# A change to a kernel

A Trainium2 kernel in raw Bass. Each change is traced through the code before it is run; then its result is given, and at the end why.

## The inputs

From the reference program:

~~~python
D_MODEL = 2048
BATCH = 1
SEQ = 256
DEPTH = 1
DEC_BATCH = 8
DEC_SEQ = 8
PAST_LEN = 2048
PAGE_SIZE = 128
N_META = 16
MIX_WIDTH = D_MODEL
GLA_WIDTH = MIX_WIDTH // 2
GLA_HEADS = 4
GLA_DV = GLA_WIDTH // GLA_HEADS
GLA_DK = GLA_DV // 2
GLA_KEY_WIDTH = GLA_HEADS * GLA_DK
GLA_RANK = 16
GLA_GATE_NORM = 16.0
GLA_CHUNK = 64
S5_WIDTH = MIX_WIDTH - GLA_WIDTH
S5_GROUP = 16
S5_GROUPS = S5_WIDTH // S5_GROUP
S5_STATE = 64
N_GROUPS = 4
EXPERTS_PER_GROUP = 8
N_EXPERTS = N_GROUPS * EXPERTS_PER_GROUP
EXPERT_HIDDEN = D_MODEL // 4
TOP_K = 2
EXPERT_BLOCK = 128
EPS = 1e-6
IN_COLS = 2 * GLA_KEY_WIDTH + 2 * GLA_WIDTH + GLA_RANK + S5_WIDTH
kernel_name = 'hymba_gla_s5_hmoe_step'
~~~

The reference program's inputs, by name, type and shape:

~~~text
x_prompt: float32 [1, 256, 2048]
x_sample: float32 [8, 8, 2048]
state_gla: float32 [1, 8, 4, 128, 256]
state_s5_re: float32 [1, 8, 64, 64]
state_s5_im: float32 [1, 8, 64, 64]
meta: float32 [16, 2048]
g_mix: float32 [1, 2048]
w_in: float32 [1, 2048, 4112]
w_gk2: float32 [1, 16, 512]
b_gk: float32 [1, 512]
g_gla: float32 [1, 4, 256]
lam_re: float32 [1, 64, 64]
lam_im: float32 [1, 64, 64]
log_dt: float32 [1, 64]
s5_b_re: float32 [1, 64, 64, 16]
s5_b_im: float32 [1, 64, 64, 16]
s5_c_re: float32 [1, 64, 16, 64]
s5_c_im: float32 [1, 64, 16, 64]
d_skip: float32 [1, 64, 16]
w_glu: float32 [1, 1024, 1024]
b_glu: float32 [1, 1024]
w_out: float32 [1, 2048, 2048]
g_ffn: float32 [1, 2048]
w_rg: float32 [1, 2048, 4]
b_rg: float32 [1, 4]
w_re: float32 [1, 4, 2048, 8]
b_re: float32 [1, 4, 8]
w_gate: float32 [1, 32, 2048, 512]
w_up: float32 [1, 32, 2048, 512]
w_down: float32 [1, 32, 512, 2048]
g_final: float32 [2048]
~~~

## The kernel

This version passes the check below. Parts that the changes do not touch are left out, as marked.

~~~python
import math
from contextlib import ExitStack
import concourse.bass as bass
from concourse import mybir
F32 = mybir.dt.float32
I32 = mybir.dt.int32
U32 = mybir.dt.uint32
BF16 = mybir.dt.bfloat16
ALU = mybir.AluOpType
ACT = mybir.ActivationFunctionType
AX = mybir.AxisListType
D = 2048
KT = D // 128
N_META, SEQ, NSEQ, DSEQ = 16, 256, 8, 8
NPRE = N_META + SEQ
NS = NSEQ * DSEQ
T = NPRE + NS
TO = SEQ + NS
# ... lines 19 to 26 left out
NCS = NS // CL
NCH = NCP + NCS
SPC = CL // DSEQ
NG, EPG, NE, HID = 4, 8, 32, 512
CAP = 32
EPR = 4
SLOTS = EPR * CAP
# ... lines 34 to 40 stand in the diff
MAGIC = 1.5 * 2.0 ** 23
TWO_PI_1 = 6.28125
TWO_PI_2 = 0.0019350051879882812
TWO_PI_3 = 2.0 * math.pi - TWO_PI_1 - TWO_PI_2
BIG = 3.0e38
NO_ROW = 4096
# ... lines 47 to 67 left out
    def sync(self):
        if self.n:
            self.eng.wait_ge(self.sem, self.n)
class Region:
    def __init__(self, arena, start, size):
        self.arena, self.at, self.end = arena, start, start + size
    def take(self, *shape, parts=128):
        n = int(math.prod(shape))
        a = self.arena[0:parts, self.at:self.at + n]
        self.at += n
        assert self.at <= self.end, (self.at, self.end)
        if len(shape) == 1:
            return a
        names = "abcd"[:len(shape)]
        return a.rearrange(f"p ({' '.join(names)}) -> p {' '.join(names)}", **dict(zip(names[1:], shape[1:])))
def bc(ap, axis, n):
    shape = list(ap.shape)
    assert shape[axis] == 1
    shape[axis] = n
    return ap.broadcast_to(shape)
def build(nc, A):
    ctx = ExitStack()
    with ctx:
        def sem(name):
            return ctx.enter_context(nc.semaphore(name))
        arena = ctx.enter_context(nc.sbuf_tensor("arena", [128, ARENA], F32))
        ps = ctx.enter_context(nc.psum_tensor("ps", [128, 8, 512], F32))
        SIZE_A, SIZE_B, SIZE_C, SIZE_D = 24576, 8192, 5120, 12288
        at_b = SIZE_A
        at_c = at_b + SIZE_B
        at_d = at_c + SIZE_C
        at_x = at_d + SIZE_D
        ra = Region(arena, 0, SIZE_A)
        E = ra.take(2, 2, 4 * T)
        E = [E[:, b].rearrange("p r (j t) -> p r j t", j=4) for b in range(2)]
        at_xn = ra.at
        xnT = ra.take(KT, T)
        at_u = ra.at
# ... lines 106 to 108 left out
        at_v = ra.at
        vT = ra.take(2, NCH, H * CL)
        rT = ra.take(8, TO)
        aT = ra.take(T, parts=RANK)
        at_g = ra.at
        bG = ra.take(NCH, H, CL)
        wgk = ra.take(H * DK, parts=RANK)
        wa = ra.take(KT, RANK)
        gmask32 = ra.take(384)
        glu_t = [Region(arena, ra.at - 384, 384).take(TO), Region(arena, at_g - T, T).take(TO)]
        xr = arena[0:XT_ROWS, at_v:at_v + 3 * D].rearrange("p (t d) -> p t d", t=3)
        r = Region(arena, at_g, NCH * H * CL)
        h0 = r.take(2, NSEQ, NJ)
        ah0 = r.take(2, NJ, NSEQ)
        r = Region(arena, 0, at_xn)
        sstate = [r.take(SPC, H, DV), Region(arena, at_xn, 4096).take(SPC, H, DV)]
# ... lines 125 to 129 left out
        o_all = Region(arena, at_u, 2688).take(NCH - 1, DV)
        r = Region(arena, 0, SIZE_A)
        wpiece = [r.take(2048) for _ in range(12)]
        ring = [arena[:, at_b + 4096 * i:at_b + 4096 * (i + 1)] for i in range(2)]
        r = Region(arena, at_b, SIZE_B)
        Psel = r.take(3, SLOTS)
        slot = r.take(SLOTS)
        destf = r.take(3, 2)
# ... lines 138 to 144 stand in the diff
        ssq, slotq = r.take(4), r.take(1)
        fold2, x4h = r.take(2, CAP), r.take(EPR)
        r = Region(arena, at_b + D, SIZE_B - D)
        xT = r.take(KT, SLOTS)
        GUs = r.take(HID)
        Hs = r.take(4, CAP)
        HT = r.take(4, CAP)
        xrow = r.take(D)
        rt = Region(arena, at_b + SIZE_B - 1024, 1024)
        mixT = Region(arena, at_c, SIZE_C).take(16, TO)
        hnT = Region(arena, at_c, SIZE_C).take(KT, TO)
        r = Region(arena, at_c, SIZE_C)
        Os = r.take(D)
        slotB, ewtB = r.take(2, TO), r.take(2, TO)
        Wh, Wsel = r.take(2, TO), r.take(TO)
        diag = Region(arena, at_c, D).take(3, 4, 128)
        r = Region(arena, at_c, 8 * TO)
# ... lines 162 to 165 left out
        r = Region(arena, at_c + 8 * TO, 8 * TO)
        Bt = r.take(2, NJ, 16)
        At = r.take(2, NJ, 17)
        r = Region(arena, at_c + 8 * TO, 512)
# ... lines 170 to 172 left out
        r = Region(arena, at_d, SIZE_D)
        eb = r.take(NCH, H, CL)
        en = r.take(NCH, H, CL)
        at_z = r.at
        zT = r.take(8, TO)
        at_S = r.at
        S = r.take(H, DV)
        BT = r.take(2, 8, 128)
        CT = r.take(2, 8, 128)
        at_m = r.at
# ... lines 183 to 187 left out
        pad = Region(arena, at_z, 2560).take(2, 8, 128)
        c_ld = Region(arena, at_S, 1024).take(2, 8, P)
        r = Region(arena, at_d, 2816)
        P1, P2 = r.take(2, T), r.take(2, T)
        Gs = [r.take(2, T), r.take(2, T)]
        ets = Region(arena, at_d, 1344).take(4, 17, 16)
        hrow = Region(arena, at_d, 6144).take(3, D)
        hn = Region(arena, at_d + 6144, 6144).take(3, D)
        r = Region(arena, at_x, ARENA - at_x)
        ident = r.take(128)
# ... lines 198 to 200 left out
        gmix = r.take(KT)
        warm = r.take(1, parts=1)
        at_vec = r.at
        ggla, dsk, bgk, bglu = r.take(8), r.take(8), r.take(H), r.take(8)
        vecs = arena[:, at_vec:at_vec + 28]
        at_x2 = r.at
        Q1 = [r.take(2, T), r.take(2, T)]
        Q2 = r.take(2, T)
        dec = [r.take(T), r.take(T)]
        r = Region(arena, at_x2, 2688)
        Kexp = r.take(H * SPC, 128)
        Vn = [r.take(DV) for _ in range(2)]
        gffn = Region(arena, at_x2, 2688).take(D)
# ... lines 214 to 222 stand in the diff
        ewt = r.take(3, 2)
        slotp = r.take(1)
        slotpi = r.take(1).bitcast(I32)
        ovexp = r.take(EPR * NOP).bitcast(I32)
        novf = r.take(1).bitcast(I32)
        ssum = r.take(16)
        tri, ones = r.take(128), r.take(128)
        iota32 = r.take(NE)
# ... lines 231 to 239 stand in the diff
        tri16, ones16 = r.take(64).bitcast(BF16), r.take(64).bitcast(BF16)
        x4, x1 = r.take(3, NG), r.take(3, 1)
        u2 = [r.take(3, 2) for _ in range(6)]
        u1 = [r.take(3, 1) for _ in range(6)]
        cnt, ov, ovc, t32 = r.take(NE), r.take(NE), r.take(NE), [r.take(NE), r.take(NE)]
        novb = r.take(NE)
        logT = Region(arena, at_b + D, 2 * TO).take(2, TO, parts=NL)
        ovcmp = r.take(EPR * NOP, NE)
        ovf = r.take(EPR * NOP)
        hjunk = Region(arena, at_d + 6144 + 1024, 256).take(256)
        xss = Region(arena, at_g + 1024, 16).take(2, 3)
# ... lines 251 to 316 left out
        ffn_loaded = sem("ffn_loaded")
        wr_ready = sem("wr_ready")
# ... lines 319 to 323 left out
        logits_done = sem("logits_done")
# ... lines 325 to 333 left out
        p_step, p_half = sem("p_step"), sem("p_half")
        p_ready = sem("p_ready")
        x_turned = sem("x_turned")
        hn_stored = sem("hn_stored")
        xrow_cleared = sem("xrow_cleared")
        rows_named, row_known, rows_loaded = sem("rows_named"), sem("row_known"), sem("rows_loaded")
# ... lines 340 to 358 left out
        gfinX_loaded = sem("gfinX_loaded")
# ... lines 360 to 376 left out
        TR = [128, 128, 64]
        BU = [(2, 3), (5, 6)]
        (LR, LI, LDT, DT, X, TH, N_, R_, T1, T2, CARG, MAG, SI, CO, ABR, ABI, DEN, RDEN, FR, FI) = range(20)
# ... lines 380 to 385 left out
        hn_rows = nc.dram_tensor("hn_rows", (TO, D), F32, kind="Internal").ap()
# ... lines 387 to 392 left out
        def _(sp):
# ... lines 394 to 413 left out
            sp.dma_start(ldt_ld, A["log_dt"][0].rearrange("(j g) -> j g", g=2)).then_inc(ldt_loaded, 16)
            for r_, name in enumerate(("lam_re", "lam_im")):
                sp.dma_start(lam_ld[:, r_, :], A[name][0].rearrange("(j g) p -> j (g p)", g=2)).then_inc(lam_loaded, 16)
            sp.dma_start(xr[0:N_META, 0, :], A["meta"]).then_inc(x_loaded[0], 16)
# ... lines 418 to 433 left out
            sp.dma_start(wgk, A["w_gk2"][0]).then_inc(small_loaded, 16)
# ... lines 435 to 447 left out
            def expert_weights(e, first, pieces):
                for j in pieces[::2]:
# ... lines 450 to 455 left out
                    if first is not None:
                        sp.wait_ge(weights_used, 12 * first + (used - 12))
# ... lines 458 to 461 left out
            sp.dma_start(A["new_gla_prompt"][0, 0].rearrange("h k v -> k h v"), S).then_inc(s_stored, 16)
# ... lines 463 to 485 left out
            for t in range(3):
                sp.wait_ge(fin_ready, t + 1)
                sp.dma_start(outs[t], hn[0:TR[t], t, :]).then_inc(y_stored, 16)
            sp.wait_ge(y_scattered, 32)
        @block.gpsimd
        def _(pool):
# ... lines 492 to 500 left out
            keep(ident, [[1, 128]], 0, -1).then_inc(ident_made, 1)
# ... lines 502 to 633 left out
            e2 = [(pr(T1), pr(T2)), (pr(X), pr(TH))]
            st.sync()
            st(gp.tensor_copy(Bt[:, 0, :, 1:2], e[0].unsqueeze(2)))
            st(gp.tensor_copy(Bt[:, 1, :, 1:2], e[1].unsqueeze(2)))
            for lvl, (tab, w) in enumerate([(Bt, 2), (Bt, 4), (Bt, 8), (At, 1), (At, 2), (At, 4), (At, 8), (At, 16)]):
                n = e2[lvl % 2]
                cmul(tuple(x.unsqueeze(2) for x in n), tuple(x.unsqueeze(2) for x in e), e, 1)
# ... lines 641 to 662 left out
            for r_, name in enumerate(("re", "im")):
                pool.dma_start(A[f"new_s5_{name}_prompt"].rearrange("l b (j g) p -> (l b j) (g p)", g=2),
                               hlT[0:NJ, 3 * r_, :]).then_inc(stores, 16)
                dst = A[f"new_s5_{name}_sample"].rearrange("l b (j g) p -> (l b j) (g p)", g=2)
# ... lines 667 to 671 left out
            pool.dma_start(hrow[:, 0, :], A["x_prompt"][0, 0:128, :]).then_inc(res_loaded, 16)
            pool.dma_start(hrow[:, 1, :], A["x_prompt"][0, 128:256, :]).then_inc(res_loaded, 16)
            pool.dma_start(hrow[0:NS, 2, :], A["x_sample"].rearrange("b t d -> (b t) d")).then_inc(res_loaded, 16)
            pool.wait_ge(stores, 6 * 16)
            pool.dma_start(gffn, A["g_ffn"].broadcast_to([128, D])).then_inc(ffn_loaded, 16)
# ... lines 677 to 695 stand in the diff
            st(gp.iota(toki, pattern=[[-128, 3]], base=NO_ROW, channel_multiplier=-1))
            st.sync()
            st(gp.affine_select(out=tri, in_=tri, compare_op=ALU.is_ge, fill=0.0, base=-1, pattern=[[1, 128]],
                                channel_multiplier=-1))
# ... lines 700 to 705 stand in the diff
            st.sync()
            pool.sem_inc(rconst, 1)
            for x in range(2):
                st(gp.tensor_tensor(fold2[:, x], ident[:, 2 * CAP * x:2 * CAP * x + CAP],
                                    ident[:, 2 * CAP * x + CAP:2 * CAP * x + 2 * CAP], ALU.add))
            st(gp.tensor_copy(slotL.rearrange("p (x s) -> p x s", x=4), bc(sloti[:, SLOTS - CAP:SLOTS].unsqueeze(1), 1, 4)))
            st(gp.tensor_scalar(slotq, slotp, float(SLOTS * (NROUND - 1)), None, ALU.add))
            st(gp.tensor_tensor(x4h, hmask, iota32[:, 0:EPR], ALU.mult))
            st.sync()
            st(gp.tensor_scalar(slotL, slotL, float(SLOTS * (NROUND - 1)), None, ALU.add))
            st(gp.tensor_tensor(fold.rearrange("p (x s) -> p x s", x=4), bc(fold2[:, 0:1], 1, 4), bc(fold2[:, 1:2], 1, 4),
# ... lines 717 to 721 left out
            pool.sem_inc(rconst, 1)
            for t in range(3):
                pool.wait_ge(hn_ready, t + 1)
                pool.dma_start(hn_rows[128 * t:128 * t + TR[t], :], hn[0:TR[t], t, :]).then_inc(hn_stored, 16)
            pool.dma_start(gfin, A["g_final"].rearrange("(a d) -> a d", a=1).broadcast_to([128, D])).then_inc(gfin_loaded, 16)
# ... lines 727 to 738 stand in the diff
                                        bounds_check=TO - 1, oob_is_err=False).then_inc(rows_loaded, 16)
            pool.wait_ge(rows_ready, 2)
            pool.wait_ge(y_stored, 48)
            pool.wait_ge(yq_final, 1)
            pool.indirect_dma_start(out=A["y_prompt"].rearrange("b t (x d) -> (b t x) d", x=4),
                                    out_offset=bass.IndirectOffsetOnAxis(ap=row_p, axis=0), in_=yq, in_offset=None,
                                    bounds_check=4 * SEQ - 1, oob_is_err=False).then_inc(y_scattered, 16)
            pool.indirect_dma_start(out=A["y_sample"].rearrange("b t (x d) -> (b t x) d", x=4),
                                    out_offset=bass.IndirectOffsetOnAxis(ap=row_s, axis=0), in_=yq, in_offset=None,
                                    bounds_check=4 * NS - 1, oob_is_err=False).then_inc(y_scattered, 16)
        @block.scalar
        def _(act):
            sc = nc.scalar
            st = Steps(act, act_steps)
            act.dma_start(gmix, A["g_mix"][0].rearrange("(p k) -> p k", k=KT)).then_inc(gmix_loaded, 16)
            act.dma_start(vec_ld[0:8], A["g_gla"][0].rearrange("h (m p) -> (h m) p", p=128)).then_inc(vec_loaded, 16)
            act.dma_start(vec_ld[8:16], A["d_skip"][0].rearrange("(c g) x -> c (g x)", g=8)).then_inc(vec_loaded, 16)
            act.dma_start(vec_ld[16:20], A["b_gk"][0].rearrange("(h p) -> h p", p=128)).then_inc(vec_loaded, 16)
            act.dma_start(vec_ld[20:28], A["b_glu"][0].rearrange("(c p) -> c p", p=128)).then_inc(vec_loaded, 16)
            act.wait_ge(ident_made, 1)
            def load_table(func):
                st.sync()
                st(sc.activation(warm, ident[0:1, 0:1], func))
            load_table(ACT.Sqrt)
            def square(t):
                act.wait_ge(x_loaded[t], (32, 16, 32)[t])
                ejunk = arena[0:XT_ROWS, D * t:D * t + D]
# ... lines 766 to 787 left out
            sc.activation(pr(MAG), pr(X), ACT.Exp).then_inc(trig_ready, 1)
# ... lines 789 to 806 left out
            def evacuate(p):
# ... lines 808 to 832 left out
                elif kind == "r":
                    sc.activation(rT[:, i, :], src[:, 0:TO], ACT.Silu).then_inc(proj_read, 1)
                else:
                    if i >= 2:
                        act.wait_ge(mix_s5, i - 1)
                    sc.activation(glu_t[i % 2], src[:, 0:TO], ACT.Sigmoid, bias=bglu[:, i:i + 1]).then_inc(proj_read, 1)
# ... lines 839 to 902 left out
            for i in range(8):
                for t in range(3):
# ... lines 905 to 907 left out
                    sc.activation(hjunk[0:TR[t]], hrow[0:TR[t], t, 256 * i:256 * i + 256], ACT.Square,
                                  accum_out=ssp[0:TR[t], t, i:i + 1]).then_inc(h_ss, 1)
            act.wait_ge(h_rstd, 1)
            sc.activation(ssum[:, 0:3], ssum[:, 0:3], ACT.Sqrt).then_inc(h_rstd, 1)
            for n in range(12):
                t, g_ = n // 4, n % 4
                act.wait_ge(hn_turned, n + 1)
                sc.activation(hnT[:, 4 * g_:4 * g_ + 4, 128 * t:128 * t + TR[t]],
                              ps[:, XB[n % 4], 0:4 * TR[t]].rearrange("p (k t) -> p k t", k=4), ACT.Copy).then_inc(hnT_ready, 1)
            load_table(ACT.Exp)
            act.wait_ge(logits_done, 1)
            sc.activation(logT[:, 1], ps[64:64 + NL, 7, 0:TO], ACT.Copy).then_inc(logitsT_ready, 1)
# ... lines 920 to 923 left out
            def expert(m, i, inputs, last=False):
# ... lines 925 to 936 left out
                for x in range(2):
                    sc.activation(Os[CAP * i:CAP * i + CAP, 512 * x:512 * x + 512],
                                  ps[CAP * x:CAP * x + CAP, 6 + i % 2, :], ACT.Copy).then_inc(out_a, 1)
# ... lines 940 to 963 left out
            def token_root(t):
# ... lines 965 to 968 left out
                sc.activation(ssum[0:TR[t], 8 + t:9 + t], ssum[0:TR[t], 8 + t:9 + t], ACT.Sqrt).then_inc(fin_rstd[t], 1)
# ... lines 970 to 988 left out
        def _(dve):
            ve = nc.vector
            st = Steps(dve, dve_steps)
            def root_inverse(t):
                v = xss[0:XT_ROWS, 0, t:t + 1]
                dve.wait_ge(xn_sq, t + 1)
                ve.tensor_scalar(v, v, 1.0 / D, EPS, ALU.mult, ALU.add).then_inc(xn_mean, 1)
# ... lines 996 to 1001 left out
            ve.tensor_copy(ldt_x, bc(ldt_ld.unsqueeze(2), 2, P)).then_inc(ldt_spread, 1)
# ... lines 1003 to 1008 left out
            for n in range(12):
                t, g = n // 4, n % 4
                dve.wait_ge(xn_turned, n + 1)
                ve.tensor_tensor(xnT[:, 4 * g:4 * g + 4, XT_ROWS * t:XT_ROWS * t + XT_ROWS],
                                 ps[:, XB[n % 4], 0:4 * XT_ROWS].rearrange("p (k t) -> p k t", k=4),
                                 bc(gmix[:, 4 * g:4 * g + 4].unsqueeze(2), 2, XT_ROWS), ALU.mult).then_inc(xn_ready, 1)
# ... lines 1015 to 1036 left out
            def forward(j):
# ... lines 1038 to 1051 left out
                first = P1[:, :, NPRE:T:DSEQ]
# ... lines 1053 to 1060 left out
            def rotate_back(j):
                c, q = j // 4, j % 4
                cs, sn = (bc(E[c % 2][:, r_:r_ + 1, q, :], 1, 2) for r_ in range(2))
                g_, q1 = Gs[j % 2], Q1[j % 2]
# ... lines 1065 to 1075 left out
            def read_y(c):
                dve.wait_ge(h_used, 4 * (c + 1))
                dve.wait_ge(vec_ready, 1)
                ve.scalar_tensor_tensor(out=zT[:, c, :], in0=uT[:, c, N_META:T], scalar=dsk[:, c:c + 1],
                                        in1=ps[:, YB[c % 2], 0:TO], op0=ALU.mult, op1=ALU.add).then_inc(y_read, 1)
# ... lines 1081 to 1119 left out
            ve.tensor_tensor(bp, bc(lastp, 2, CL), bp, ALU.subtract).then_inc(gate_b, 1)
            ve.tensor_tensor(bs, bc(lasts, 2, DSEQ), bs, ALU.subtract).then_inc(gate_b, 1)
# ... lines 1122 to 1181 left out
            st(ve.tensor_tensor(rT, rT, bc(ggla.unsqueeze(2), 2, TO), ALU.mult))
# ... lines 1183 to 1193 left out
            for i in range(8):
                for t in range(3):
# ... lines 1196 to 1199 left out
                    else:
                        d_ = hrow[0:NS, t, 256 * i:256 * i + 128]
                        st(ve.tensor_tensor(d_, d_, ps[0:NS, OB[i % 2][t], 0:128], ALU.add))
                        d_ = hrow[0:NS, t, 256 * i + 128:256 * i + 256]
                        ve.tensor_tensor(d_, d_, ps[NS:2 * NS, OB[i % 2][t], 0:128], ALU.add).then_inc(h_added, 1)
            dve.wait_ge(rconst, 1)
            st(ve.tensor_copy(tri16, tri))
            st(ve.tensor_copy(ones16, ones))
            dve.wait_ge(h_ss, 24)
            for t in range(3):
                st(ve.tensor_reduce(ssum[0:TR[t], t:t + 1], ssp[0:TR[t], t, :], AX.X, ALU.add))
            st.sync()
            ve.tensor_scalar(ssum[:, 0:3], ssum[:, 0:3], 1.0 / D, EPS, ALU.mult, ALU.add).then_inc(h_rstd, 1)
            dve.wait_ge(h_rstd, 2)
# ... lines 1214 to 1220 stand in the diff
                                        in1=gffn[rr], op0=ALU.mult, op1=ALU.mult).then_inc(hn_ready, 1)
            dve.wait_ge(logitsT_ready, 1)
            ve.tensor_tensor(logT[:, 0], logT[:, 1], ps[0:NL, 7, 0:TO], ALU.add).then_inc(logitsT_ready, 1)
            dve.wait_ge(logits_turned, 1)
            for t in range(3):
# ... lines 1226 to 1267 stand in the diff
            st(ve.tensor_reduce(u1[0], x4, AX.X, ALU.add))
            st(ve.tensor_scalar(u1[1], x1, 1.0, None, ALU.add))
            st.sync()
            st(ve.tensor_tensor(u1[2], u1[0], u1[1], ALU.mult))
            st.sync()
            st(ve.reciprocal(ewt[:, :, 0:1], u1[2]))
# ... lines 1274 to 1300 stand in the diff
            st(ve.tensor_scalar(u2[1], u2[1], float(NE - 1), float(CAP), ALU.add, ALU.mult))
            st.sync()
            st(ve.tensor_tensor(u2[1], u2[1], u2[2], ALU.mult))
            st.sync()
            st(ve.tensor_tensor(u2[3], u2[3], u2[1], ALU.add))
            st.sync()
            ve.tensor_copy(destf, u2[3]).then_inc(dest_ready, 1)
            st.sync()
            st(ve.tensor_tensor(ovcmp[0:1], bc(ovc[0:1, :].unsqueeze(1), 1, EPR * NOP),
                                bc(iota32[0:1, 0:EPR * NOP].unsqueeze(2), 2, NE), ALU.is_le))
            st(ve.tensor_scalar(novb[0:1], ovc[0:1, NE - 1:NE].broadcast_to([1, NE]), 1.0 / EPR, None, ALU.mult))
            st.sync()
            st(ve.tensor_reduce(ovf[0:1], ovcmp[0:1], AX.X, ALU.add))
            st(ve.tensor_tensor(novb[0:1], novb[0:1], iota32[0:1], ALU.is_gt))
            st.sync()
            st(ve.tensor_scalar(ovf[0:1], ovf[0:1], float(NE - 1), None, ALU.min))
            st(ve.tensor_reduce(ov[0:1, 0:1], novb[0:1], AX.X, ALU.add))
            st.sync()
            st(ve.tensor_copy(ovexp[0:1], ovf[0:1]))
            st(ve.tensor_copy(novf[0:1], ov[0:1, 0:1]))
            st.sync()
            dve.sem_inc(small_done, 1)
            def to_diagonals():
                for t in range(3):
                    for k in range(4):
                        src = (destf, ewt)[k // 2][0:TR[t], t, k % 2:k % 2 + 1]
                        ve.tensor_scalar(diag[0:TR[t], t, k, 0:TR[t]], ident[0:TR[t], 0:TR[t]], src, None, ALU.mult)\
                            .then_inc(diag_ready, 1)
            def spread_copies():
                for i, dst in enumerate((slotB, ewtB)):
                    dve.wait_ge(spread_done, i + 1)
                    ve.tensor_copy(dst, ps[:, 4 + 2 * i:6 + 2 * i, 0:TO]).then_inc(spread_copied, 1)
            def way_back(m, column=slotp):
                if isinstance(m, int) and m == 0:
                    dve.wait_ge(spread_copied, 2)
                elif column is not slotp:
                    dve.wait_ge(wsel_ready, m)
                    dve.wait_ge(sc_done, 6 * m)
                else:
                    dve.wait_ge(whalf, m)
                    ve.tensor_scalar(slotp, slotp, float(SLOTS), None, ALU.add).then_inc(wstep, 1)
# ... lines 1342 to 1344 left out
                ve.scalar_tensor_tensor(out=Wh, in0=slotB, scalar=column, in1=ewtB, op0=ALU.is_equal, op1=ALU.mult)\
# ... lines 1346 to 1348 left out
            def add_part(m, i, last=False):
# ... lines 1350 to 1352 left out
                d_ = hrow[0:TR[t], t, 1024 * j:1024 * j + 1024]
                ve.tensor_tensor(d_, d_, ps[0:TR[t], b_:b_ + 2, :].rearrange("p b c -> p (b c)"), ALU.add)\
                    .then_inc(last_added if last else sc_added, 1)
            def expert(m, i, inputs, ahead=None, sel=None, column=slotp):
                n, first = EPR * m + i, isinstance(m, int) and m == 0
                back = i == 0 and not first
                if i == 0 and inputs is not None:
                    x_parts(inputs)
                    if sel is not None:
                        select(sel)
                    if first:
                        to_diagonals()
                if back:
                    for x in range(5):
                        add_part(m - 1, x)
# ... lines 1368 to 1374 stand in the diff
                dve.wait_ge(silu_ready, n + 1)
                ve.tensor_tensor(HT, Hs, gate_up(i)[:, :, 1, :], ALU.mult)\
                    .then_inc(hid_ready, 1)
                if back:
                    add_part(m - 1, 5)
                if first and not i:
# ... lines 1381 to 1383 left out
                elif sel is not None:
                    select(sel)
                dve.wait_ge(weights_used, 12 * (n + 1))
                if not first:
                    dve.wait_ge(sc_done, 6 * m)
                for x in range(2, 4):
                    ve.tensor_copy(Os[CAP * i:CAP * i + CAP, 512 * x:512 * x + 512],
                                   ps[CAP * x:CAP * x + CAP, 6 + i % 2, :]).then_inc(out_b, 1)
            def x_parts(m):
                for i in (1, 3):
# ... lines 1394 to 1403 stand in the diff
                for t in range(3):
# ... lines 1405 to 1411 stand in the diff
            expert(0, 3, 1, None, 2)
            with dve.Fori(1, NROUND - 2) as m:
                expert(m, 0, None, m + 1)
                expert(m, 1, None)
                expert(m, 2, None)
                expert(m, 3, m + 1, None, m + 2)
            expert(NROUND - 2, 0, None, NROUND - 1)
            for i in range(1, EPR):
                expert(NROUND - 2, i, None, None, NROUND if i == EPR - 1 else None)
            dve.wait_ge(whalf, NROUND - 1)
            ve.tensor_scalar(slotp, slotp, float(SLOTS), None, ALU.add).then_inc(wskip, 1)
            dve.wait_ge(wskip, 1)
            n_over = dve.value_load(novf[0:1, 0:1], min_val=0, max_val=NOP)
            with dve.Fori(0, NOP) as o:
                with dve.If(n_over > o):
                    expert(o + (NROUND - 1), 0, o + (NROUND - 1), None, o + (NROUND + 1))
                    for i in range(1, EPR):
                        expert(o + (NROUND - 1), i, None)
                dve.nop()
            dve.wait_ge(gfin_loaded, 16)
            def last_norm(t):
                rr = slice(0, TR[t])
                x_ = ssum[rr, 8 + t:9 + t]
                dve.wait_ge(fin_rstd[t], 1)
                ve.tensor_scalar(x_, x_, 1.0 / D, EPS, ALU.mult, ALU.add).then_inc(fin_ss[t], 1)
# ... lines 1437 to 1441 left out
            m_last = n_over + (NROUND - 1)
# ... lines 1443 to 1445 left out
            ve.tensor_reduce(wrow, Wsel, AX.X, ALU.add).then_inc(wrow_ready, 1)
            expert(m_last, 1, None)
            dve.wait_ge(p_ready, 3 * (m_last + 2))
            for t in range(3):
                ve.tensor_scalar(Psel[:, t], slotL, destf[:, t, 0:1], None, ALU.is_equal).then_inc(p_half, 1)
            dve.wait_ge(p_half, 3 * (m_last + 3))
            for t in range(3):
                ve.scalar_tensor_tensor(out=Psel[:, t], in0=slotL, scalar=destf[:, t, 1:2], in1=Psel[:, t],
                                        op0=ALU.is_equal, op1=ALU.add).then_inc(p_ready, 1)
# ... lines 1455 to 1457 left out
            add_part(m_last, 1, True)
            add_part(m_last, 2, True)
            last_norm(0)
            add_part(m_last, 3, True)
# ... lines 1462 to 1468 stand in the diff
            ve.tensor_tensor(rowf, rowf, xcol, ALU.add).then_inc(rowf_ready, 1)
            dve.wait_ge(rowf_ready, 2)
            ve.tensor_copy(row_p, rowf).then_inc(rows_ready, 1)
            ve.tensor_scalar(rowc, rowf, 4.0 * SEQ, 4.0 * NO_ROW, ALU.is_lt, ALU.mult).then_inc(rowf_ready, 1)
# ... lines 1473 to 1488 left out
            ve.tensor_scalar(ssq[:, 1:2], ps[:, 1, 2:3], 1.0 / D, EPS, ALU.mult, ALU.add).then_inc(yq_root, 1)
# ... lines 1490 to 1497 left out
        def _(pe):
            te = nc.tensor
            pe.wait_ge(ident_made, 1)
            pe.wait_ge(lam_loaded, 32)
            for r_ in range(2):
                te.transpose(ps[:, 4, NJ * r_:NJ * r_ + NJ], lam_ld[:, r_, :], ident[0:NJ, 0:NJ])
            pe.wait_ge(ldt_spread, 1)
            te.transpose(ps[:, 4, 2 * NJ:3 * NJ], ldt_x.rearrange("j g p -> j (g p)"), ident[0:NJ, 0:NJ])
            pe.wait_ge(vec_loaded, 64)
            te.transpose(ps[:, 4, 3 * NJ:3 * NJ + 28], vec_ld, ident[0:28, 0:28]).then_inc(prm_turned, 1)
# ... lines 1508 to 1658 left out
            for c in range(NCH - 1):
                pe.wait_ge(o_scaled, c + 1)
                for hf in range(2):
# ... lines 1662 to 1664 left out
                    te.transpose(ps[:, XB[n % 4], 0:128], o_all[:, c, 128 * hf:128 * hf + 128], ident).then_inc(o_turned, 1)
            pe.wait_ge(mix_s5, 8)
            pe.wait_ge(mix_gla, 2 * (NCH - 1))
            for i in range(8):
# ... lines 1669 to 1671 left out
                for t in range(3):
                    if i >= 2:
                        pe.wait_ge(h_added, 3 * (i - 2) + t + 1)
                    for m in range(16):
                        if t < 2:
                            mm = te.matmul(ps[:, OB[i % 2][t], 0:256], mixT[:, m, 128 * t:128 * t + 128], w[:, m, :],
                                           start=(m == 0), stop=(m == 15))
                        else:
                            for x in range(2):
                                mm = te.matmul(ps[NS * x:NS * x + NS, OB[i % 2][t], 0:128], mixT[:, m, SEQ:TO],
# ... lines 1682 to 1684 left out
            for n in range(12):
                t, g_ = n // 4, n % 4
# ... lines 1687 to 1689 left out
                for k in range(4):
                    mm = te.transpose(ps[:, XB[n % 4], TR[t] * k:TR[t] * k + TR[t]], hn[0:TR[t], t, 4 * g_ + k:D:KT],
                                      ident[0:TR[t], 0:TR[t]])
                mm.then_inc(hn_turned, 1)
            pe.wait_ge(hnT_ready, 12)
            for k in range(KT):
                mm = te.matmul(ps[64 * (k % 2):64 * (k % 2) + NL, 7, 0:TO], Wr[:, k, :], hnT[:, k, :],
                               start=(k < 2), stop=(k >= KT - 2))
            mm.then_inc(logits_done, 1)
            pe.wait_ge(logitsT_ready, 2)
            for t in range(3):
                mm = te.transpose(ps[0:TR[t], 4, NL * t:NL * t + NL], logT[:, 0, 128 * t:128 * t + TR[t]], ident[0:NL, 0:NL])
            mm.then_inc(logits_turned, 1)
# ... lines 1703 to 1709 stand in the diff
                pe.wait_ge(p_ready, 3 * (sel + 1))
                for i in quarters:
                    if i == 2:
                        pe.wait_ge(xT_a, 2 * m + 1)
                    if i == 3:
                        pe.wait_ge(xT_b, 2 * m + 1)
                    for k in range(4):
                        for t in range(3):
# ... lines 1718 to 1737 stand in the diff
                for k in range(4):
                    for t in range(3):
                        mm = te.matmul(ps[:, 4 + k, 128 * t:128 * t + TR[t]], ones[0:TR[t], :],
                                       diag[0:TR[t], t, k, 0:TR[t]], start=True, stop=True)
                    if k % 2:
                        mm.then_inc(spread_done, 1)
            def add_back(m, i, last=False):
                t, j = i // 2, i % 2
                b_ = 2 if last and i % 2 else 4
                rows = slice(0, SLOTS - CAP if last else SLOTS)
# ... lines 1748 to 1758 left out
                for x in range(2):
                    mm = te.matmul(ps[0:TR[t], b_ + x, :], Wsel[rows, 128 * t:128 * t + TR[t]],
                                   Os[rows, 1024 * j + 512 * x:1024 * j + 512 * x + 512], start=True, stop=True)
                mm.then_inc(sc_done, 1)
            def take_rows(m):
                pe.wait_ge(p_ready, 3 * (m + 3))
                for t in range(3):
                    te.matmul(ps[:, 1, 0:1], Psel[0:TR[t], t, :], tokf[0:TR[t], t:t + 1], start=(t == 0), stop=(t == 2))
                pe.wait_ge(wrow_ready, 1)
                pe.wait_ge(rconst, 2)
                te.matmul(ps[:, 1, 1:2], fold[SLOTS - CAP:SLOTS, :], wrow[SLOTS - CAP:SLOTS], start=True, stop=True)\
                  .then_inc(rows_named, 1)
                pe.wait_ge(last_added, 6)
                for t in range(3):
                    for x in range(4):
                        mm = te.matmul(ps[CAP * x:CAP * x + CAP, 6, :], Psel[0:TR[t], t, CAP * x:CAP * x + CAP],
                                       hrow[0:TR[t], t, 512 * x:512 * x + 512], start=(t == 0), stop=(t == 2))
                mm.then_inc(hsel_done, 1)
            def expert(m, i, inputs, ahead=None, rows_of=None):
                n, first = EPR * m + i, isinstance(m, int) and m == 0
                back = i == 0 and not first
# ... lines 1780 to 1786 stand in the diff
                    elif i == 0 and inputs is not None:
                        gather(inputs, range(4), inputs + 1)
                    pe.wait_ge(xT_a, 2 * m + 2)
                    pe.wait_ge(xT_b, 2 * m + 2)
                if last:
                    for x in range(4):
                        add_back(m, x, True)
                for q in range(4):
# ... lines 1795 to 1801 left out
                    for k in range(2):
                        for x in range(4):
                            up, at = x // 2, 2 * k + x % 2
                            mm = te.matmul(ps[CAP * x:CAP * x + CAP, 0, :], xT[:, 4 * q + at, CAP * i:CAP * i + CAP],
                                           wpiece[4 * (q // 2) + 2 * up + q % 2][:, HID * at:HID * at + HID],
                                           start=(q == 0 and k == 0), stop=(q == 3 and k == 1))
                        if k == 1:
                            mm.then_inc(weights_used, 2)
                        if back and q in (1, 2):
                            add_back(m - 1, 2 * (q - 1) + k)
# ... lines 1812 to 1818 stand in the diff
                    add_back(m - 1, 4)
                elif i and inputs is not None:
                    turn_rows(inputs)
                if ahead is not None:
                    name_rows(ahead)
# ... lines 1824 to 1826 left out
                for k in range(4):
                    at = 256 * (i % 2) + 2 * CAP * k
                    mm = te.matmul(ps[:, 1, at:at + 2 * CAP], GUs[:, k:HID:4], fold2.rearrange("p x t -> p (x t)"),
# ... lines 1830 to 1836 left out
                elif not first or i >= 2:
                    pe.wait_ge(out_a, 2 * (n - 1))
                    pe.wait_ge(out_b, 2 * (n - 1))
                for k in range(4):
                    if k % 2 == 0:
                        pe.wait_ge(piece_loaded[8 + k], 16 * (n + 1))
                    for x in range(4):
                        mm = te.matmul(ps[CAP * x:CAP * x + CAP, 6 + i % 2, :], HT[:, k, :],
# ... lines 1845 to 1851 left out
            with pe.Fori(1, NROUND - 2) as m:
# ... lines 1853 to 1856 left out
            expert(NROUND - 2, 0, None, NROUND - 1)
            for i in range(1, EPR):
                expert(NROUND - 2, i, None)
# ... lines 1860 to 1870 left out
            te.matmul(ps[:, 1, 2:3], fold, ssq[:, 0:1], start=True, stop=True).then_inc(yq_folded, 1)
# ... lines 1872 to 1893 left out
~~~

## The check

Each version is built for the chip and then run in the instruction-level simulator with its race detector on. The run must end, and the outputs must be finite and agree with the reference within bounds. A version can fail by a data race, a semaphore race, a deadlock, NaN or inf, wrong values, a read of memory that it has not written, or a refusal by the build. The simulator fills memory that was never written with NaN and refuses most reads of bytes that still belong to an earlier tile.

## Change 1, to the kernel above

~~~diff
--- before.py
+++ after.py
@@ -34,7 +34,8 @@
 NA = 2 * TO
 NOVF = (NA - 1) // (CAP + 1)
 NROUND = NE // EPR
-NL = NG + NE
+GPAD = 8
+NL = GPAD + NE
 NOP = (NOVF + EPR - 1) // EPR
 EPS = 1e-6
 OFF_Q, OFF_K, OFF_V, OFF_R, OFF_A, OFF_U = 0, 512, 1024, 2048, 3072, 3088
@@ -138,7 +139,9 @@
         tokf, toki = r.take(3), r.take(3).bitcast(I32)
         rowid = r.take(1).bitcast(I32)
         fold, slotL = r.take(128), r.take(128)
+        Psel2 = Region(arena, r.at, 384).take(3, SLOTS)
         hsel, gfinX = r.take(512), r.take(512)
+        xrow0 = Region(arena, at_c + D, D).take(D)
         yq = Region(arena, at_c + D, 512).take(512)
         xcol, wrow, wq, rowf, rowc = r.take(1), r.take(1), r.take(1), r.take(1), r.take(1)
         row_p, row_s = r.take(1).bitcast(I32), r.take(1).bitcast(I32)
@@ -214,9 +217,9 @@
         gfin = Region(arena, at_x2, 2688).take(D)
         hlT = Region(arena, at_x2, 2688).take(6, 128)
         r = Region(arena, at_x2 + D, 640)
-        Wr = r.take(KT, NG + NE)
-        br = r.take(NG + NE)
-        ssp = r.take(3, 8)
+        Wr = r.take(KT, NL)
+        r = Region(arena, at_x + 128, 128)
+        br, ssp = r.take(NL), r.take(3, 8)
         wrg_ld = Region(arena, at_d + 6144, 64).take(KT, NG)
         wre_ld = Region(arena, at_d + 6208, 512).take(NG, KT, EPG)
         r = rt
@@ -231,9 +234,9 @@
         iota32i = r.take(NE).bitcast(I32)
         sloti = r.take(SLOTS).bitcast(I32)
         r = Region(arena, at_b + D + KT * SLOTS, 2048)
-        Lg = r.take(3, NG + NE)
-        lg8, gmx, gix, gidx = r.take(3, 8), r.take(3, 8), r.take(3, 8).bitcast(U32), r.take(3, 1)
-        ohg, lem, lsel = r.take(3, NG), r.take(3, NG, EPG), r.take(3, 8)
+        Lg = r.take(3, NL)
+        gmx, gix, gidx = r.take(3, 8), r.take(3, 8).bitcast(U32), r.take(3, 1)
+        off, lem, egrp = r.take(3, NE), r.take(3, NE), r.take(NE)
         v8, ix8, eid = r.take(3, 8), r.take(3, 8).bitcast(U32), r.take(3, 2)
         M, Mx = r.take(3, 2, NE), r.take(3, 2, NE)
         M01 = r.take(3 * NE // 2).bitcast(BF16).rearrange("p (t e) -> p t e", t=3)
@@ -677,19 +680,20 @@
             pool.dma_start(wrg_ld, A["w_rg"][0].rearrange("(p k) g -> p k g", k=KT)).then_inc(ffn_loaded, 16)
             pool.dma_start(wre_ld, A["w_re"][0].rearrange("g (p k) e -> p g k e", k=KT)).then_inc(ffn_loaded, 16)
             pool.dma_start(br[:, 0:NG], A["b_rg"].broadcast_to([128, NG])).then_inc(ffn_loaded, 16)
-            pool.dma_start(br[:, NG:], A["b_re"].rearrange("l g e -> l (g e)").broadcast_to([128, NE])).then_inc(ffn_loaded, 16)
+            pool.dma_start(br[:, GPAD:], A["b_re"].rearrange("l g e -> l (g e)").broadcast_to([128, NE])).then_inc(ffn_loaded, 16)
             pool.wait_ge(ffn_loaded, 80)
+            gp.memset(Wr[:, :, NG:GPAD], 0.0).then_inc(wr_ready, 1)
+            gp.memset(br[:, NG:GPAD], -BIG).then_inc(wr_ready, 1)
             gp.tensor_copy(Wr[:, :, 0:NG], wrg_ld).then_inc(wr_ready, 1)
             for g_ in range(NG):
-                gp.tensor_copy(Wr[:, :, NG + EPG * g_:NG + EPG * g_ + EPG], wre_ld[:, g_]).then_inc(wr_ready, 1)
-            pool.wait_ge(wr_ready, 5)
+                gp.tensor_copy(Wr[:, :, GPAD + EPG * g_:GPAD + EPG * g_ + EPG], wre_ld[:, g_]).then_inc(wr_ready, 1)
+            pool.wait_ge(wr_ready, 7)
             st(gp.memset(hn[NS:, 2, :], 0.0))
             st.sync()
             pool.wait_ge(wout_done, 24)
             st(gp.memset(ones, 1.0))
             st(gp.memset(tri, 1.0))
             st(gp.memset(Lg, 0.0))
-            st(gp.memset(lg8, -BIG))
             st(gp.memset(ssum, 1.0))
             st(gp.iota(sloti, pattern=[[1, SLOTS]], base=0, channel_multiplier=0))
             st(gp.iota(slotpi, pattern=[[0, 1]], base=0, channel_multiplier=1))
@@ -700,6 +704,7 @@
             st(gp.iota(iota32i, pattern=[[1, NE]], base=0, channel_multiplier=0))
             st.sync()
             st(gp.tensor_copy(iota32, iota32i))
+            st(gp.tensor_copy(egrp.rearrange("p (g e) -> p g e", g=NG), bc(iota32i[:, 0:NG].unsqueeze(2), 2, EPG)))
             st(gp.tensor_copy(slot, sloti))
             st(gp.tensor_copy(slotp, slotpi))
             st(gp.tensor_copy(tokf, toki))
@@ -727,12 +732,20 @@
             for x in range(4):
                 pool.dma_start(gfinX[CAP * x:CAP * x + CAP], A["g_final"][512 * x:512 * x + 512]
                                .rearrange("(a d) -> a d", a=1).broadcast_to([CAP, 512])).then_inc(gfinX_loaded, 16)
+            pool.wait_ge(logits_done, 1)
+            gp.memset(xrow0, 0.0).then_inc(xrow_cleared, 1)
+            pool.wait_ge(xrow_cleared, 1)
+            pool.wait_ge(hn_stored, 48)
+            pool.wait_ge(row_known, 1)
+            pool.indirect_dma_start(out=xrow0, out_offset=None, in_=hn_rows,
+                                    in_offset=bass.IndirectOffsetOnAxis(ap=rowid, axis=0),
+                                    bounds_check=TO - 1, oob_is_err=False).then_inc(rows_loaded, 16)
             pool.wait_ge(small_done, 1)
             gp.memset(xrow, 0.0).then_inc(xrow_cleared, 1)
-            pool.wait_ge(xrow_cleared, 1)
-            pool.wait_ge(hn_stored, 48)
+            pool.wait_ge(xrow_cleared, 2)
             for m in range(1, NROUND):
-                pool.wait_ge(row_known, m)
+                pool.wait_ge(row_known, m + 1)
+                pool.wait_ge(rows_loaded, 16 * m)
                 pool.wait_ge(x_turned, 4 * m)
                 pool.indirect_dma_start(out=xrow, out_offset=None, in_=hn_rows,
                                         in_offset=bass.IndirectOffsetOnAxis(ap=rowid, axis=0),
@@ -1214,7 +1227,7 @@
             st(ve.reciprocal(ssum[:, 4:7], ssum[:, 0:3]))
             st.sync()
             dve.wait_ge(ffn_loaded, 80)
-            dve.wait_ge(wr_ready, 5)
+            dve.wait_ge(wr_ready, 7)
             for t in range(3):
                 rr = slice(0, TR[t])
                 ve.scalar_tensor_tensor(out=hn[rr, t, :], in0=hrow[rr, t, :], scalar=ssum[rr, 4 + t:5 + t],
@@ -1226,42 +1239,31 @@
                 rr = slice(0, TR[t])
                 st(ve.tensor_tensor(Lg[rr, t, :], ps[rr, 4, NL * t:NL * t + NL], br[rr], ALU.add))
             st.sync()
-            st(ve.tensor_copy(lg8[:, :, 0:NG], Lg[:, :, 0:NG]))
-            st.sync()
             for t in range(3):
-                st(ve.max(gmx[:, t, :], lg8[:, t, :]))
+                st(ve.max(gmx[:, t, :], Lg[:, t, 0:GPAD]))
             st.sync()
             for t in range(3):
-                st(ve.max_index(gix[:, t, :], gmx[:, t, :], lg8[:, t, :]))
+                st(ve.max_index(gix[:, t, :], gmx[:, t, :], Lg[:, t, 0:GPAD]))
             ve.tensor_tensor(x4, Lg[:, :, 0:NG], bc(gmx[:, :, 0:1], 2, NG), ALU.subtract).then_inc(ex_in, 1)
             st.sync()
             st(ve.tensor_copy(gidx, gix[:, :, 0:1]))
             st.sync()
-            st(ve.tensor_tensor(ohg, bc(iota32[:, 0:NG].unsqueeze(1), 1, 3), bc(gidx, 2, NG), ALU.is_equal))
-            st.sync()
             for t in range(3):
-                st(ve.tensor_tensor(lem[:, t], Lg[:, t, NG:].rearrange("p (g e) -> p g e", g=NG),
-                                    bc(ohg[:, t, :].unsqueeze(2), 2, EPG), ALU.mult))
+                st(ve.tensor_scalar(off[:, t], egrp, gidx[:, t], -BIG, ALU.not_equal, ALU.mult))
+            st.sync()
+            st(ve.tensor_tensor(lem, Lg[:, :, GPAD:], off, ALU.add))
             st.sync()
             for t in range(3):
-                st(ve.tensor_reduce(lsel[:, t, :], lem[:, t].rearrange("p g e -> p e g"), AX.X, ALU.add))
+                st(ve.max(v8[:, t, :], lem[:, t, :]))
             st.sync()
             for t in range(3):
-                st(ve.max(v8[:, t, :], lsel[:, t, :]))
-            st.sync()
-            for t in range(3):
-                st(ve.max_index(ix8[:, t, :], v8[:, t, :], lsel[:, t, :]))
+                st(ve.max_index(ix8[:, t, :], v8[:, t, :], lem[:, t, :]))
             ve.tensor_tensor(x1, v8[:, :, 1:2], v8[:, :, 0:1], ALU.subtract).then_inc(ex_in, 1)
             st.sync()
             st(ve.tensor_copy(eid, ix8[:, :, 0:2]))
-            st(ve.tensor_scalar(gidx, gidx, float(EPG), None, ALU.mult))
-            st.sync()
-            st(ve.tensor_tensor(eid, eid, bc(gidx, 2, 2), ALU.add))
             st.sync()
             for k in range(2):
                 st(ve.tensor_tensor(M[:, :, k, :], bc(iota32.unsqueeze(1), 1, 3), bc(eid[:, :, k:k + 1], 2, NE), ALU.is_equal))
-            st.sync()
-            st(ve.memset(M[NS:, 2], 0.0))
             st.sync()
             ve.tensor_tensor(M01, M[:, :, 0, :], M[:, :, 1, :], ALU.add).then_inc(m_ready, 1)
             dve.wait_ge(ex_out, 2)
@@ -1274,27 +1276,37 @@
             st.sync()
             st(ve.tensor_tensor(ewt[:, :, 1:2], ewt[:, :, 0:1], x1, ALU.mult))
             dve.wait_ge(rank_done, 1)
-            st(ve.tensor_copy(cnt, ps[:, 4, 3 * NE:4 * NE]))
-            st.sync()
-            st(ve.tensor_scalar(t32[0], cnt, 1.0, 1.0 / CAP, ALU.max, ALU.mult))
-            st.sync()
-            st(ve.tensor_scalar(t32[1], t32[0], -(CAP + 1) / (2.0 * CAP), MAGIC, ALU.add, ALU.add))
-            st.sync()
-            st(ve.tensor_scalar(ov, t32[1], -MAGIC, None, ALU.add))
-            st.sync()
-            st(ve.tensor_tensor_scan(ovc, ones[:, 0:NE], ov, 0.0, ALU.mult, ALU.add))
             for t in range(3):
                 st(ve.tensor_tensor(Mx[:, t], M[:, t], bc(ps[:, 4, NE * t:NE * t + NE].unsqueeze(1), 1, 2), ALU.mult))
             st.sync()
+            st(ve.tensor_reduce(u2[0], Mx, AX.X, ALU.add))
+            st.sync()
+            st(ve.tensor_scalar(u2[2], u2[0], CAP - 0.5, None, ALU.is_ge))
+            st(ve.scalar_tensor_tensor(out=u2[3], in0=eid, scalar=float(CAP), in1=u2[0], op0=ALU.mult, op1=ALU.add))
+            st.sync()
+            st(ve.scalar_tensor_tensor(out=u2[4], in0=u2[2], scalar=float(NO_ROW), in1=u2[3], op0=ALU.mult, op1=ALU.add))
+            st.sync()
+            for k, to, count in ((0, Psel, p_ready), (1, Psel2, p_half)):
+                for t in range(3):
+                    ve.tensor_scalar(to[:, t], slot, u2[4][:, t, k:k + 1], None, ALU.is_equal).then_inc(count, 1)
+            st(ve.tensor_copy(cnt, ps[:, 4, 3 * NE:4 * NE]))
+            st.sync()
+            st(ve.tensor_scalar(t32[0], cnt, 1.0, 1.0 / CAP, ALU.max, ALU.mult))
+            st.sync()
+            st(ve.tensor_scalar(t32[1], t32[0], -(CAP + 1) / (2.0 * CAP), MAGIC, ALU.add, ALU.add))
+            st.sync()
+            st(ve.tensor_scalar(ov, t32[1], -MAGIC, None, ALU.add))
+            dve.wait_ge(rows_named, 1)
+            ve.tensor_scalar(rowid, ps[:, 3, 0:1], -1.0, float(NO_ROW), ALU.mult, ALU.add).then_inc(row_known, 1)
+            st.sync()
+            st(ve.tensor_tensor_scan(ovc, ones[:, 0:NE], ov, 0.0, ALU.mult, ALU.add))
+            st.sync()
             st(ve.tensor_tensor(ov, ovc, ov, ALU.subtract))
-            st(ve.tensor_reduce(u2[0], Mx, AX.X, ALU.add))
             st.sync()
             for t in range(3):
                 st(ve.tensor_tensor(Mx[:, t], M[:, t], bc(ov.unsqueeze(1), 1, 2), ALU.mult))
-            st(ve.tensor_scalar(u2[2], u2[0], CAP - 0.5, None, ALU.is_ge))
             st.sync()
             st(ve.tensor_reduce(u2[1], Mx, AX.X, ALU.add))
-            st(ve.scalar_tensor_tensor(out=u2[3], in0=eid, scalar=float(CAP), in1=u2[0], op0=ALU.mult, op1=ALU.add))
             st.sync()
             st(ve.tensor_tensor(u2[1], u2[1], eid, ALU.subtract))
             st.sync()
@@ -1368,7 +1380,7 @@
                 dve.wait_ge(weights_used, 12 * n + 8)
                 ve.tensor_copy(GUs, ps[:, 0, :]).then_inc(gu_copied, 1)
                 if ahead is not None:
-                    dve.wait_ge(rows_named, ahead)
+                    dve.wait_ge(rows_named, ahead + 1)
                     ve.tensor_scalar(rowid, ps[:, 3, 0:1], -1.0, float(NO_ROW), ALU.mult, ALU.add).then_inc(row_known, 1)
                 if i and inputs is not None:
                     x_parts(inputs)
@@ -1394,10 +1406,9 @@
                     dve.wait_ge(x_turned, 4 * m + i + 1)
                     ve.tensor_copy(xT[:, 4 * i:4 * i + 4].rearrange("p k t -> p (k t)"), ps[:, 3, :]).then_inc(xT_b, 1)
             def select(m):
-                if not (isinstance(m, int) and m == 0):
-                    dve.wait_ge(p_ready, 3 * m)
-                    ve.tensor_scalar(slot, slot, float(SLOTS), None, ALU.add).then_inc(p_step, 1)
-                    dve.wait_ge(p_step, m)
+                dve.wait_ge(p_ready, 3 * m)
+                ve.tensor_scalar(slot, slot, float(SLOTS), None, ALU.add).then_inc(p_step, 1)
+                dve.wait_ge(p_step, m)
                 for t in range(3):
                     ve.tensor_scalar(Psel[:, t], slot, destf[:, t, 0:1], None, ALU.is_equal).then_inc(p_half, 1)
                 dve.wait_ge(p_half, 3 * m + 3)
@@ -1405,7 +1416,6 @@
                     ve.scalar_tensor_tensor(out=Psel[:, t], in0=slot, scalar=destf[:, t, 1:2], in1=Psel[:, t],
                                             op0=ALU.is_equal, op1=ALU.add).then_inc(p_ready, 1)
             dve.wait_ge(dest_ready, 1)
-            select(0)
             expert(0, 0, 0, 1, 1)
             expert(0, 1, None)
             expert(0, 2, None)
@@ -1462,7 +1472,7 @@
             add_part(m_last, 4, True)
             last_norm(1)
             add_part(m_last, 5, True)
-            dve.wait_ge(rows_named, NROUND)
+            dve.wait_ge(rows_named, NROUND + 1)
             ve.tensor_copy(wq, ps[:, 1, 1:2]).then_inc(wq_ready, 1)
             ve.tensor_scalar(rowf, ps[:, 1, 0:1], -4.0, 4.0 * NO_ROW, ALU.mult, ALU.add).then_inc(rowf_ready, 1)
             dve.wait_ge(rowf_ready, 1)
@@ -1703,7 +1713,7 @@
             pe.wait_ge(m_ready, 1)
             for t in range(4):
                 for t2 in range(min(t + 1, 3)):
-                    mm = te.matmul(ps[:, 4, NE * t:NE * t + NE], tri16 if t2 == t else ones16, M01[:, t2, :],
+                    mm = te.matmul(ps[:, 4, NE * t:NE * t + NE], (tri16 if t2 == t else ones16)[0:TR[t2]], M01[0:TR[t2], t2, :],
                                    start=(t2 == 0), stop=(t2 == min(t, 2)))
             mm.then_inc(rank_done, 1)
             def gather(m, quarters=range(4), sel=0):
@@ -1718,20 +1728,29 @@
                             mm = te.matmul(ps[:, 2 + i % 2, SLOTS * k:SLOTS * (k + 1)], hn[:, t, 4 * i + k:D:KT],
                                            Psel[:, t, :], start=(t == 0), stop=(t == 2))
                     mm.then_inc(x_turned, 1)
+            def name_first_rows():
+                pe.wait_ge(p_ready, 3)
+                for t in range(3):
+                    te.matmul(ps[:, 3, 0:1], Psel[0:TR[t], t, :], tokf[0:TR[t], t:t + 1], start=(t == 0), stop=False)
+                pe.wait_ge(p_half, 3)
+                for t in range(3):
+                    mm = te.matmul(ps[:, 3, 0:1], Psel2[0:TR[t], t, :], tokf[0:TR[t], t:t + 1], start=False, stop=(t == 2))
+                mm.then_inc(rows_named, 1)
             def name_rows(m):
                 pe.wait_ge(p_ready, 3 * (m + 1))
                 for t in range(3):
                     mm = te.matmul(ps[:, 3, 0:1], Psel[0:TR[t], t, :], tokf[0:TR[t], t:t + 1], start=(t == 0), stop=(t == 2))
                 mm.then_inc(rows_named, 1)
-            def turn_rows(m, loads=None):
-                pe.wait_ge(rows_loaded, 16 * m if loads is None else 16 * loads)
-                for i in range(4):
+            def turn_rows(m, loads=None, quarters=range(4)):
+                first = isinstance(m, int) and m == 0
+                pe.wait_ge(rows_loaded, 16 * (m + 1) if loads is None else 16 * (loads + 1))
+                for i in quarters:
                     if i == 2:
                         pe.wait_ge(xT_a, 2 * m + 1)
                     if i == 3:
                         pe.wait_ge(xT_b, 2 * m + 1)
                     for k in range(4):
-                        mm = te.transpose(ps[:, 2 + i % 2, SLOTS * k:SLOTS * (k + 1)], xrow[:, 4 * i + k:D:KT], ident)
+                        mm = te.transpose(ps[:, 2 + i % 2, SLOTS * k:SLOTS * (k + 1)], (xrow0 if first else xrow)[:, 4 * i + k:D:KT], ident)
                     mm.then_inc(x_turned, 1)
             def spread():
                 pe.wait_ge(diag_ready, 12)
@@ -1780,7 +1799,8 @@
                 start = first and not i
                 last = rows_of is not None and i == EPR - 1
                 if start:
-                    gather(0, range(2))
+                    name_first_rows()
+                    turn_rows(0, None, range(2))
                 else:
                     if rows_of is not None and i == 0:
                         turn_rows(m, rows_of)
@@ -1812,7 +1832,7 @@
                         if last and q == 0:
                             add_back(m, 4 + k, True)
                     if start and q < 2:
-                        gather(0, range(2 + q, 3 + q))
+                        turn_rows(0, None, range(2 + q, 3 + q))
                 if start:
                     spread()
                 elif back:
~~~

### Trace

**1. The hunks.**
- `NL` goes from 36 to 40, with `GPAD = 8`.
- New `Psel2` lies over `hsel`, and new `xrow0` is at `at_c + D`.
- `Wr` becomes [16,40]; `br` and `ssp` move to `at_x + 128`.
- The router scratch drops `lg8`, `ohg` and `lsel`, and gains `off`, `egrp` and a flat `lem`.
- Pool: two pad memsets, `wr_ready` 7, an `egrp` copy, a first indirect load into `xrow0`, and shifted `row_known`, `rows_loaded` and `xrow_cleared` counts.
- DVE: masked selection of experts, no `M` memset, early `Psel`/`Psel2`, an early `rowid`, `rows_named` shifted by one, and `select(0)` gone.
- PE: rank matmuls on `TR[t2]` rows, `name_first_rows`, and `turn_rows(0)` in place of `gather(0)`.

**2. Space.** `Wr` takes 16*40 = 640 of 640. `br` and `ssp` take 40+24 = 64 of 128. Scratch from `Lg`: 120+24+24+3 = 171; `off`, `lem`, `egrp` 224 gives 395; `v8`, `ix8`, `eid` 54 gives 449; `M`, `Mx`, `M01` 432 gives 881; `tri16`, `ones16` 128 gives 1009; `x4`, `x1`, `u2`, `u1` 69 gives 1078; `cnt`, `ov`, `ovc`, `t32` 160 gives 1238; `novb` 32 gives 1270. NOVF = 639//33 = 19, so NOP = 5 and `ovcmp` 640 plus `ovf` 20 end at 1930. The region has 2048, so it fits.

**3. What do `br` and `ssp` overwrite?** `at_x + 128` follows `ident`, and its owner is in lines 198-200, left out. The `br` DMA is issued after `pool.wait_ge(stores, 6 * 16)` and after the `gffn` load, which itself overwrites `Kexp`. That places it late, but the last reader of the hidden buffer cannot be named. It stays a residual risk.

**4. Are the pads initialised and ordered?** Increments on `wr_ready`: 2 memsets + 1 + 4 = 7. Pool and DVE both wait for 7. PE reaches `Wr` through `hnT_ready`, `hn_turned` and `hn_ready`, the last coming after DVE's wait. Logits land on partitions 64..103 and 0..39, inside the array. Three transposes fill columns 0..119 of bank 4. `Lg` pads become 0 + (-3e38), finite.

**5. Is the selection equal?** `ve.max` on `Lg[:, t, 0:GPAD]` has eight elements; pads never win on real rows. `gidx[:, t]` is a [128,1] scalar. `off` is -BIG outside the group and -0 inside; -3e38 plus a logit stays within fp32. The group's eight logits are the top eight of `lem`, so indices 0 and 1 are global expert ids and the old `EPG` scaling is rightly gone. `egrp` is written by Pool from `iota32i` after an `st.sync()`, and the next sync precedes `rconst`, which DVE waited on.

**6. Do rows 64..127 of tile 2 pollute anything without `memset(M[NS:, 2])`?** `Lg` there is 0, so `M` is finite and nonzero. The rank matmul takes `M01[0:TR[t2], t2, :]` with 64 weight rows, while its output still covers 128 partitions, so the counts ignore them and no rank is unwritten. A later `gather` multiplies those `Psel` rows by `hn[NS:, 2]`, which is memset to zero. `name_rows` and `take_rows` cut to `TR`.

**7. First slots.** `u2[4]` is eid*32 + rank, plus 4096 when rank ≥ 32. Slots 0..127 thus match experts 0..3 with rank below 32, as the full destination would. `st.sync()` stands between `u2[4]` and its readers. Six matmuls accumulate in bank 3, with `start` only at the first. A filled slot gives 4096-row and `rowid` = row; an empty one gives 4096, above `TO - 1`, skipped and left at the memset zero.

**8. Is `Psel2` safe?** Offsets from `at_b`: 384+128+6+6+1+256 = 781, so `Psel2` is 781..1164. `gfinX` starts at 1293, so its DMA misses it. `hsel` itself is filled only in the final round.

**9. Semaphores at the start.** DVE raises `p_ready` to 3 and `p_half` to 3. PE waits for both and then raises `rows_named` to 1. DVE waits for that before the first `rowid`, `row_known` = 1. Pool has waited on `logits_done`, `xrow_cleared` 1 and `hn_stored` 48, then loads; `rows_loaded` = 16 admits `turn_rows(0)`. None of these waits needs `small_done`, so no cycle appears.

**10. Does `select(1)` overwrite live data?** It waits `p_ready` ≥ 3, steps `slot`, writes `Psel`, and waits `p_half` ≥ 6 = 3+3. PE's reads of the old `Psel` and `Psel2` ended before `rows_named` 1, which DVE already passed; that same wait orders the `Psel2` reads of `slot`. For `m=2`: `p_ready` 6, `p_half` 9, both agree.

**11. Later counts.** `ahead=1`: `rows_named` 2, then `row_known` 2. The second `rowid` write follows `x_parts(0)`, which waits `x_turned` 4, hence `rows_loaded` 16, hence the first DMA has read `rowid`. Pool `m=1` waits 2, 16 and 4; `m=4` waits 5, 64 and 16; `m=7` waits 8, 112 and 28. Round 7 on PE needs 16*8 = 128 and eight loads exist; the caller's `rows_of` is left out. Names: 1+7+1 = 9 = `NROUND + 1`.

**12. Does `xrow0` collide?** It spans 2048..4095 of region C, over `slotB`, `ewtB`, `Wh` and part of `Wsel`, and formerly `hnT`. The memset waits `logits_done`, so `hnT` is finished. `diag` ends at 1536. `slotB` is written only after `spread_done`, whose matmuls follow all quarters of `turn_rows(0)` on PE; the Trainium skill's TensorE page says matmuls complete in program order, and a transpose is one. No collision.

**13. Banks.** DVE reads bank 4 for `Mx` before it raises `p_ready`, and for `cnt` while PE may write bank 3, different banks as the skill's PSUM page asks. PE touches bank 4 again in `spread()`, after `diag_ready` 12, issued behind those reads. DVE's bank 3 read for `rowid` precedes PE's quarter 1 through `row_known` and `rows_loaded`.

**14. Old `xrow` and scratch.** Its memset still waits `small_done`. `xT` lies below the `Lg` region, so of the router's buffers the early xT copies touch only the finished `logT`. `GUs` is written by DVE after its own scratch work.

**15. Weighing.** No printed line yields a fault. The riskiest new access is `xrow0` over `slotB`, closed by `mm.then_inc(spread_done, 1)` behind the last `turn_rows(0, ...)`. The hidden owner of `at_x + 128` remains the main doubt, as a possible race. The forecast is that the version passes.

Verdict before the run: it passes the check (chance of passing: 82 in 100).

### Result

The version passed the check. It also gave the right result on a Trainium2 chip.

## Why change 1 passed

A near version failed with a data race:

~~~text
RaceCondition: Single-core race (core 0)
WRITE(arena) without proper synchronization with prior op WRITE(arena) that updates gfinX_loaded to 16, but this WRITE only waited on gfinX_loaded >= 0. The prior op is SDMA packets on SWDGE queue 0 (qPoolDynamic) engines 0,1,2,3,4,5,6,7,8,9,10,11,12,13,14,15 (#18 on engine 0).
Prior Instruction I-832 :  PL DMACopy out=[dt.float32@arena_set+25869:[[53188, 32], [1, 512]]] in=[dt.float32@in_g_final_set:[[0, 32], [1, 512]]] queue=qPoolDynamic mode=Copy oob_is_err=True cce_op=AluOpType.bypass single_packet=False ant_dge_precooked=False  update:S[gfinX_loaded]+=16
[cut]
~~~

From that version to this one:

~~~diff
--- before.py
+++ after.py
@@ -140,6 +140,6 @@
         rowid = r.take(1).bitcast(I32)
         fold, slotL = r.take(128), r.take(128)
+        Psel2 = Region(arena, r.at, 384).take(3, SLOTS)
         hsel, gfinX = r.take(512), r.take(512)
-        Psel2 = Region(arena, at_b + 2048 - 384, 384).take(3, SLOTS)
         xrow0 = Region(arena, at_c + D, D).take(D)
         yq = Region(arena, at_c + D, 512).take(512)
~~~

The near version breaks where `Psel2` lies. It is written by `ve.tensor_scalar(to[:, t], slot, ...)` with no wait on `gfinX_loaded`. Here `Psel2 = Region(arena, r.at, 384)` starts where `hsel` starts: 384+128+6+6+1+256 = 781 floats past `at_b`, so it covers 781 to 1164. `hsel` covers 781 to 1292 and `gfinX` 1293 to 1804.

The message confirms the sum: the DMA writes from 25869, and 25869 - 24576 = 1293. That is `gfinX`, loaded early by Pool from `g_final`.

In the near version `Psel2` began at `at_b + 2048 - 384`, covering 1664 to 2047, so 141 floats (1664 to 1804) lay under that DMA. The later write had waited only for `gfinX_loaded >= 0`. The message cuts off the second instruction, but `Psel2` is the only buffer that moved between the two versions, so it is the `Psel2` compare. The rule comes from the message: a DMA's write and a later compute write by an engine to the same bytes need proper synchronization between them, here a wait on `gfinX_loaded`.

Lying over `hsel` is safe by time. PE's last read of `Psel2` precedes `rows_named` 1, while the selection that feeds `hsel_done` is issued only after `pe.wait_ge(last_added, 6)`. The copy into `hsel` itself is left out. What the near version does on a chip is not run.

The trace in hindsight. Step 8 decided it. It computed `Psel2` as 781 to 1164 and stated that `gfinX` "starts at 1293, so its DMA misses it", which is the near version's fault exactly. Step 15 ranked `xrow0` over `slotB` as the riskiest access; the near run points at `Psel2` beside `gfinX`. Step 3 left the hidden owner of `at_x + 128` open; its "late" rests on the printed waits, but the last reader is not printed. The pass shows that the checker found no race there. Steps 8 and 11 also leaned on left-out lines, for the fill of `hsel` and for `rows_of`. The separate chip run gave the right result.

To carry over. When a new buffer is laid over part of a hand-placed region, add up its range in elements against each neighbour, including those filled early by a DMA that the new writer never waits for, and check that the buffer it does overlap is filled only after its last read.
